# Start-up of the first feed-forward block: gain loading, finer hand-off of the first two weight pieces, and early TensorE activity

A Trainium2 kernel in raw Bass, reviewed for correctness before it was run.

## The reference

~~~python
import jax, jax.numpy as jnp
from jax import lax
import numpy as np
D_MODEL = 2048
BATCH = 1
SEQ = 256
DEPTH = 1
MLA_HEADS = 8
MLA_Q_RANK = 512
MLA_KV_RANK = 256
MLA_NOPE_DIM = 128
MLA_ROPE_DIM = 64
MLA_V_DIM = 128
MLA_QK_DIM = MLA_NOPE_DIM + MLA_ROPE_DIM
MLA_Q_BLOCK = 128
MOBA_HEADS = 8
MOBA_HEAD_DIM = 128
MOBA_BLOCK = 256
MOBA_TOPK = 3
MOBA_Q_CHUNK = 32
MLA_WIDTH = MLA_HEADS * MLA_V_DIM
MOBA_WIDTH = MOBA_HEADS * MOBA_HEAD_DIM
MIX_WIDTH = MLA_WIDTH + MOBA_WIDTH
IN_SPLITS = (MLA_Q_RANK, MLA_KV_RANK, MLA_ROPE_DIM, MOBA_WIDTH, MOBA_WIDTH, MOBA_WIDTH)
IN_PROJ_DIM = sum(IN_SPLITS)
FFN_DIM = 5632
ROPE_THETA = 10000.0
NORM_EPS = 1e-6
NEG_INF = -1e30
kernel_name = "hymba_mla_moba_macaron_block"
def rms_norm(x, g):
    xf = x.astype(jnp.float32)
    y = xf * lax.rsqrt(jnp.mean(xf * xf, axis=-1, keepdims=True) + NORM_EPS)
    return (y * g.astype(jnp.float32)).astype(x.dtype)
def rope_tables(seq, dim):
    inv = 1.0 / (ROPE_THETA ** (jnp.arange(0, dim, 2, dtype=jnp.float32) / dim))
    ang = jnp.arange(seq, dtype=jnp.float32)[:, None] * inv[None, :]
    return jnp.cos(ang), jnp.sin(ang)
def apply_rope(x, cos, sin):
    half = x.shape[-1] // 2
    x1, x2 = x[..., :half], x[..., half:]
    c = cos.astype(x.dtype)
    s = sin.astype(x.dtype)
    return jnp.concatenate([x1 * c - x2 * s, x2 * c + x1 * s], axis=-1)
def swiglu(x, w_gate, w_up, w_down):
    return (jax.nn.silu(x @ w_gate) * (x @ w_up)) @ w_down
def mla_attention(c_q, c_kv, k_rope_raw, g_q, g_kv, w_uq, w_ukv):
    B, S, _ = c_q.shape
    H = MLA_HEADS
    q = (rms_norm(c_q, g_q) @ w_uq).reshape(B, S, H, MLA_QK_DIM).transpose(0, 2, 1, 3)
    kv = (rms_norm(c_kv, g_kv) @ w_ukv).reshape(B, S, H, MLA_NOPE_DIM + MLA_V_DIM).transpose(0, 2, 1, 3)
    q_nope, q_pe = q[..., :MLA_NOPE_DIM], q[..., MLA_NOPE_DIM:]
    k_nope, v = kv[..., :MLA_NOPE_DIM], kv[..., MLA_NOPE_DIM:]
    cos, sin = rope_tables(S, MLA_ROPE_DIM)
    q_pe = apply_rope(q_pe, cos, sin)
    k_pe = apply_rope(k_rope_raw[:, None], cos, sin)
    q = jnp.concatenate([q_nope, q_pe], axis=-1)
    k = jnp.concatenate([k_nope, jnp.broadcast_to(k_pe, (B, H, S, MLA_ROPE_DIM))], axis=-1)
    scale = MLA_QK_DIM ** -0.5
    nq = S // MLA_Q_BLOCK
    qb = q.reshape(B, H, nq, MLA_Q_BLOCK, MLA_QK_DIM).transpose(2, 0, 1, 3, 4)
    key_pos = jnp.arange(S)
    def block(args):
        qi, i = args
        s = jnp.einsum('bhqd,bhkd->bhqk', qi, k).astype(jnp.float32) * scale
        qpos = i * MLA_Q_BLOCK + jnp.arange(MLA_Q_BLOCK)
        s = jnp.where(key_pos[None, :] <= qpos[:, None], s, NEG_INF)
        p = jax.nn.softmax(s, axis=-1).astype(v.dtype)
        return jnp.einsum('bhqk,bhkd->bhqd', p, v)
    out = lax.map(block, (qb, jnp.arange(nq)))
    return out.transpose(1, 0, 3, 2, 4).reshape(B, S, H * MLA_V_DIM)
def moba_attention(q, k, v):
    B, S, _ = q.shape
    H, D, L = MOBA_HEADS, MOBA_HEAD_DIM, MOBA_BLOCK
    q = q.reshape(B, S, H, D).transpose(0, 2, 1, 3)
    k = k.reshape(B, S, H, D).transpose(0, 2, 1, 3)
    v = v.reshape(B, S, H, D).transpose(0, 2, 1, 3)
    cos, sin = rope_tables(S, D)
    q = apply_rope(q, cos, sin)
    k = apply_rope(k, cos, sin)
    nb = -(-S // L)
    pad = nb * L - S
    kp = jnp.pad(k, ((0, 0), (0, 0), (0, pad), (0, 0)))
    vp = jnp.pad(v, ((0, 0), (0, 0), (0, pad), (0, 0)))
    kb = kp.reshape(B, H, nb, L, D)
    vb = vp.reshape(B, H, nb, L, D)
    k_mean = jnp.mean(kb.astype(jnp.float32), axis=3)
    gate = jnp.einsum('bhsd,bhnd->bhsn', q.astype(jnp.float32), k_mean)
    q_blk = jnp.arange(S) // L
    past = jnp.arange(nb)[None, :] < q_blk[:, None]
    gate = jnp.where(past, gate, NEG_INF)
    n_sel = max(1, min(MOBA_TOPK, nb - 1))
    _, sel = lax.top_k(gate, n_sel)
    sel_valid = jnp.arange(n_sel)[None, :] < q_blk[:, None]
    gather = jax.vmap(jax.vmap(lambda blocks, idx: blocks[idx]))
    scale = D ** -0.5
    nc = S // MOBA_Q_CHUNK
    def chunk(c):
        t0 = c * MOBA_Q_CHUNK
        qc = lax.dynamic_slice_in_dim(q, t0, MOBA_Q_CHUNK, axis=2)
        idx = lax.dynamic_slice_in_dim(sel, t0, MOBA_Q_CHUNK, axis=2)
        valid = lax.dynamic_slice_in_dim(sel_valid, t0, MOBA_Q_CHUNK, axis=0)
        kg = gather(kb, idx)
        vg = gather(vb, idx)
        own0 = (t0 // L) * L
        k_own = lax.dynamic_slice_in_dim(kp, own0, L, axis=2)
        v_own = lax.dynamic_slice_in_dim(vp, own0, L, axis=2)
        s_sel = jnp.einsum('bhqd,bhqkld->bhqkl', qc, kg).astype(jnp.float32) * scale
        s_sel = jnp.where(valid[None, None, :, :, None], s_sel, NEG_INF)
        s_sel = s_sel.reshape(B, H, MOBA_Q_CHUNK, n_sel * L)
        s_own = jnp.einsum('bhqd,bhld->bhql', qc, k_own).astype(jnp.float32) * scale
        qpos = t0 + jnp.arange(MOBA_Q_CHUNK)
        kpos = own0 + jnp.arange(L)
        s_own = jnp.where(kpos[None, :] <= qpos[:, None], s_own, NEG_INF)
        p = jax.nn.softmax(jnp.concatenate([s_sel, s_own], axis=-1), axis=-1).astype(v.dtype)
        p_sel = p[..., :n_sel * L].reshape(B, H, MOBA_Q_CHUNK, n_sel, L)
        p_own = p[..., n_sel * L:]
        return (jnp.einsum('bhqkl,bhqkld->bhqd', p_sel, vg)
                + jnp.einsum('bhql,bhld->bhqd', p_own, v_own))
    out = lax.map(chunk, jnp.arange(nc))
    return out.transpose(1, 0, 3, 2, 4).reshape(B, S, H * D)
def setup_inputs(seed: int = 0) -> dict:
    key = jax.random.key(seed)
    ks = jax.random.split(key, 24)
    def w(k, fan_in, fan_out):
        return jax.random.normal(k, (DEPTH, fan_in, fan_out), jnp.float32) * fan_in ** -0.5
    def g(k, n):
        return 1.0 + 0.02 * jax.random.normal(k, (DEPTH, n), jnp.float32)
    return {
        "x": jax.random.normal(ks[0], (BATCH, SEQ, D_MODEL), jnp.float32),
        "ffn1_pre_g": g(ks[1], D_MODEL),
        "ffn1_w_gate": w(ks[2], D_MODEL, FFN_DIM),
        "ffn1_w_up": w(ks[3], D_MODEL, FFN_DIM),
        "ffn1_w_down": w(ks[4], FFN_DIM, D_MODEL),
        "ffn1_post_g": g(ks[5], D_MODEL),
        "mix_pre_g": g(ks[6], D_MODEL),
        "w_in": w(ks[7], D_MODEL, IN_PROJ_DIM),
        "mla_q_norm_g": g(ks[8], MLA_Q_RANK),
        "mla_kv_norm_g": g(ks[9], MLA_KV_RANK),
        "mla_w_uq": w(ks[10], MLA_Q_RANK, MLA_HEADS * MLA_QK_DIM),
        "mla_w_ukv": w(ks[11], MLA_KV_RANK, MLA_HEADS * (MLA_NOPE_DIM + MLA_V_DIM)),
        "mla_out_g": g(ks[12], MLA_WIDTH),
        "moba_out_g": g(ks[13], MOBA_WIDTH),
        "w_out": w(ks[14], MIX_WIDTH, D_MODEL),
        "mix_post_g": g(ks[15], D_MODEL),
        "ffn2_pre_g": g(ks[16], D_MODEL),
        "ffn2_w_gate": w(ks[17], D_MODEL, FFN_DIM),
        "ffn2_w_up": w(ks[18], D_MODEL, FFN_DIM),
        "ffn2_w_down": w(ks[19], FFN_DIM, D_MODEL),
        "ffn2_post_g": g(ks[20], D_MODEL),
    }
def reference(x, ffn1_pre_g, ffn1_w_gate, ffn1_w_up, ffn1_w_down, ffn1_post_g,
              mix_pre_g, w_in, mla_q_norm_g, mla_kv_norm_g, mla_w_uq, mla_w_ukv,
              mla_out_g, moba_out_g, w_out, mix_post_g,
              ffn2_pre_g, ffn2_w_gate, ffn2_w_up, ffn2_w_down, ffn2_post_g):
    cuts = list(np.cumsum(IN_SPLITS)[:-1])
    for l in range(DEPTH):
        h = swiglu(rms_norm(x, ffn1_pre_g[l]), ffn1_w_gate[l], ffn1_w_up[l], ffn1_w_down[l])
        x = x + 0.5 * rms_norm(h, ffn1_post_g[l])
        u = rms_norm(x, mix_pre_g[l])
        c_q, c_kv, k_rope, q_m, k_m, v_m = jnp.split(u @ w_in[l], cuts, axis=-1)
        a = mla_attention(c_q, c_kv, k_rope, mla_q_norm_g[l], mla_kv_norm_g[l],
                          mla_w_uq[l], mla_w_ukv[l])
        m = moba_attention(q_m, k_m, v_m)
        y = jnp.concatenate([rms_norm(a, mla_out_g[l]), rms_norm(m, moba_out_g[l])], axis=-1) @ w_out[l]
        x = x + rms_norm(y, mix_post_g[l])
        h = swiglu(rms_norm(x, ffn2_pre_g[l]), ffn2_w_gate[l], ffn2_w_up[l], ffn2_w_down[l])
        x = x + 0.5 * rms_norm(h, ffn2_post_g[l])
    return x
_drawn_inputs = setup_inputs
def setup_inputs(seed=0):
    import zlib
    import numpy as np
    out = dict(_drawn_inputs(seed))
    spreads = {}
    factors = {'ffn1_pre_g': 3.056,
     'ffn1_post_g': 4.423,
     'mla_q_norm_g': 6.387,
     'mla_kv_norm_g': 4.056,
     'mla_out_g': 22.667,
     'moba_out_g': 21.73,
     'mix_post_g': 10.629,
     'ffn2_pre_g': 19.875,
     'ffn2_post_g': 35.069}
    for name, (base, spread) in spreads.items():
        noise = np.random.default_rng([zlib.crc32(name.encode()), seed]).standard_normal(out[name].shape)
        drawn = base * np.exp(spread * noise) if base else spread * noise
        out[name] = __import__('jax').numpy.asarray(drawn.astype(out[name].dtype))
    for name, factor in factors.items():
        out[name] = (out[name] * factor).astype(out[name].dtype)
    return out
~~~

## The kernel before

This version passed the check below.

Parts that the change does not touch are left out, as marked.

~~~python
from collections import namedtuple
from contextlib import ExitStack
import numpy as np
import concourse.bass as bass
from concourse import mybir
P = 128
TILES = 2
TOKENS = P * TILES
D = 2048
DC = D // P
FFN = 5632
FB = 256
N_FB = FFN // FB
FC = FFN // P
HEADS = 8
HD = 128
ROPE = 64
Q_RANK, KV_RANK = 512, 256
QC, KVC = Q_RANK // P, KV_RANK // P
BANK = 512
RAW = 4
PIECE = 2048
ALIGN_PAD = 1920
EPS = 1e-6
MASKED = -1e30
MOBA_SCALE = float(HD) ** -0.5
MLA_SCALE = float(HD + ROPE) ** -0.5
IN_BLOCKS, UQ_BLOCKS, UKV_BLOCKS, OUT_BLOCKS = 8, 4, 4, 4
LAT = KV_RANK + ROPE
UQ_WIDTH = 2 * (HD + ROPE)
GU1 = 0
DOWN1 = GU1 + 4 * N_FB
IN = DOWN1 + FC
UQ = IN + 4 * IN_BLOCKS
UKV = UQ + UQ_BLOCKS
OUT = UKV + UKV_BLOCKS
GU2 = OUT + 4 * OUT_BLOCKS
DOWN2 = GU2 + 4 * N_FB
PIECES = DOWN2 + FC
HALF = FC // 2
B_GU1 = 0
B_IN = B_GU1 + N_FB
B_UQ = B_IN + IN_BLOCKS
B_UKV = B_UQ + UQ_BLOCKS
B_OUT = B_UKV + UKV_BLOCKS
B_GU2 = B_OUT
T_GU1 = 0
T_CQ = T_GU1 + N_FB
T_CKV = T_CQ + 1
T_QK = T_CKV + 1
T_UQ = T_QK + 4
T_UKV = T_UQ + UQ_BLOCKS
# ... lines 53 to 55 left out
G_Q, G_KV = 4 * DC, 4 * DC + QC
G_ROWS = 4 * DC + QC + KVC
VAR_STEPS, LAST_SUMS = 2 * (1 + 2 + 1 + 1 + 1 + 1 + 1 + OUT_BLOCKS + 1 + 1), 28
MOBA_TAB, MLA_TAB = 3 * HD // 2, 3 * ROPE // 2
(R_PRE1, R_POST1, R_PRE_MIX, R_Q, R_KV, R_MOBA, R_MLA, R_POST_MIX, R_PRE2, R_POST2) = range(10)
ALU = mybir.AluOpType
ACT = mybir.ActivationFunctionType
# ... lines 63 to 68 left out
def build_layer(nc, x, xT_in, stream, gains, post_gains, rope, out):
    ctx = ExitStack()
    with ctx:
        def sb(name, shape, dt=F32, stack=ctx):
            return stack.enter_context(nc.sbuf_tensor(name, shape, dt))
        def sem(name):
            return ctx.enter_context(nc.semaphore(name))
# ... lines 76 to 112 left out
        with ExitStack() as s:
            lat = sb("lat", [P, TILES, Q_RANK + KV_RANK + ROPE], F32, s)
        masked = sb("masked", [P, 2, 3 * P])
        probsT = sb("probsT", [P, 2, 3 * P])
        sb("lat_pad", [P, 128])
        turn_in = sb("turn_in", [P, TILES, BANK])
        rot_a = sb("rot_a", [P, BANK])
        rot_b = sb("rot_b", [P, BANK])
        tab_r = sb("tab_r", [P, TILES, MOBA_TAB])
        gain_row = sb("gain_row", [P, D])
        ident = sb("ident", [P, P])
        mask = sb("mask", [P, 2 * P])
        gain_in = sb("gain_in", [G_ROWS, P])
        gain = sb("gain", [P, G_ROWS])
        tab = sb("tab", [P, TILES, MOBA_TAB + MLA_TAB])
        probs = sb("probs", [P, 2, 3 * P])
        sumsq = sb("sumsq", [P, TILES, 4])
        var = sb("var", [P, 10, TILES])
        rs = sb("rs", [P, 10, TILES])
        minus_half = sb("minus_half", [P, TILES])
        peak = sb("peak", [P, 2, TILES])
        shift = sb("shift", [P, 2, TILES])
        total = sb("total", [P, 2, TILES])
        rtotal = sb("rtotal", [P, 2, TILES])
        junk_mix = probs[:, 0, 0:256].bitcast(BF16)
        banks = ctx.enter_context(nc.psum_tensor("banks", [P, 8, BANK], F32))
        xT_landed = [sem(f"xT_landed{k}") for k in range(4)]
        rows_landed = [sem(f"rows_landed{t}") for t in range(TILES)]
        gains_landed = sem("gains_landed")
        tab_landed = sem("tab_landed")
        gain_row_landed = sem("gain_row_landed")
        raw_landed = [sem(f"raw_landed{s}") for s in range(RAW)]
        stored = sem("stored")
        zeroed = sem("zeroed")
        consts_made = sem("consts_made")
        gains_turned = sem("gains_turned")
        gains_kept = sem("gains_kept")
        hi_ready = sem("hi_ready")
        lo_ready = sem("lo_ready")
        hid_hi_ready = sem("hid_hi_ready")
        piece_used = sem("piece_used")
        tile0_done = sem("tile0_done")
        rows_ready = sem("rows_ready")
        quad_turned = sem("quad_turned")
        act_hi_ready = sem("act_hi_ready")
        act_ready = sem("act_ready")
        squared = sem("squared")
        var_ready = sem("var_ready")
        rs_ready = sem("rs_ready")
        silu_ready = sem("silu_ready")
        taken = sem("taken")
        turned = sem("turned")
        kept = sem("kept")
        tab_scaled = sem("tab_scaled")
        rot_step = sem("rot_step")
        pe_rows = sem("pe_rows")
        lat_hi_ready = sem("lat_hi_ready")
        lat_ready = sem("lat_ready")
        first_landed = sem("first_landed")
        first_hi_ready = sem("first_hi_ready")
        first_lo_ready = sem("first_lo_ready")
        y_scaled = sem("y_scaled")
        last_bank_done = sem("last_bank_done")
        last_hid_ready = sem("last_hid_ready")
        last_hi_ready = sem("last_hi_ready")
        last_lo_ready = sem("last_lo_ready")
        last_var_ready = sem("last_var_ready")
        last_rs_ready = sem("last_rs_ready")
        scores_ready = sem("scores_ready")
        peaked = sem("peaked")
        shifted = sem("shifted")
        probs_ready = sem("probs_ready")
        probs_turned = sem("probs_turned")
# ... lines 186 to 195 left out
        def tile_of(t):
            return slice(t * P, (t + 1) * P)
        def quarter(k):
            return slice(k * BANK, (k + 1) * BANK)
        def down_banks(half, t):
            return ((6, 0), (2, 4))[half][t]
        def turn_at(turn, k, j):
# ... lines 203 to 214 left out
        def _(sp):
            def raw_free(pc):
                if not (isinstance(pc.index, int) and pc.index < RAW):
                    sp.wait_ge(lo_ready, pc.index - RAW + 1)
            def load(pc, width=PIECE):
                raw_free(pc)
                sp.dma_start(raw[:, pc.slot, 0:width], stream[bass.ds(pc.index, 1), :, 0:width]
                             .rearrange("o p n -> (o p) n")).then_inc(raw_landed[pc.slot], 16)
            def load_from(first, end):
                with sp.Fori(0, (end - first) // RAW) as i:
                    for n in range(RAW):
                        load(piece(first + n, i, RAW))
            def load_gain_row(n, uses):
                sp.wait_ge(y_scaled, uses)
                sp.dma_start(gain_row[:, :], post_gains[n, :].partition_broadcast(P)).then_inc(gain_row_landed, 16)
            sp.dma_start(raw[:, 0, 0:PIECE // 2], stream[0, :, 0:PIECE // 2]).then_inc(first_landed, 16)
            for n in range(RAW):
                if n:
                    load(piece(n))
                sp.dma_start(xT[:, 4 * n:4 * n + 4, :], xT_in[:, 4 * n:4 * n + 4, :]).then_inc(xT_landed[n], 16)
                if n == 0:
                    sp.dma_start(raw[:, 0, PIECE // 2:], stream[0, :, PIECE // 2:]).then_inc(raw_landed[0], 16)
            for n in range(RAW, 2 * RAW):
                load(piece(n))
# ... lines 239 to 250 left out
            for n in range(UKV_BLOCKS):
                load(piece(UKV + n), KVC * BANK)
            load_from(OUT, GU2 + 4)
            load_gain_row(2, 4 + 2 * OUT_BLOCKS)
            load_from(GU2 + 4, PIECES)
            for t in range(TILES):
                for k in range(4):
                    sp.wait_ge(rows_ready, 24 + 4 * t + k + 1)
                    sp.dma_start(out_dram[:, t, quarter(k)], rows[:, t, quarter(k)]).then_inc(stored, 16)
            sp.wait_ge(stored, 16 * 4 * TILES)
        @block.gpsimd
        def _(pool):
            nc.gpsimd.memset(ident[:, :], 0.0)
            nc.gpsimd.memset(mask[:, :], 0.0)
            nc.gpsimd.memset(minus_half[:, :], -0.5).then_inc(zeroed, 1)
            pool.wait_ge(zeroed, 1)
            nc.gpsimd.affine_select(out=ident[:, :], in_=ident[:, :], compare_op=ALU.not_equal, fill=1.0,
                                    base=0, pattern=[[-1, P]], channel_multiplier=1)
            nc.gpsimd.affine_select(out=mask[:, P:2 * P], in_=mask[:, P:2 * P], compare_op=ALU.is_ge,
                                    fill=MASKED, base=0, pattern=[[-1, P]], channel_multiplier=1)\
              .then_inc(consts_made, 1)
            steps, sums = [0], [0]
            def step(ins):
                ins.then_inc(var_ready, 1)
                steps[0] += 1
                pool.wait_ge(var_ready, steps[0])
# ... lines 277 to 307 left out
        def _(act):
            def take_high(pc, width=PIECE):
                act.wait_ge(raw_landed[pc.slot], 16 * (pc.fills + 1))
                if not (isinstance(pc.index, int) and pc.index < 2):
                    act.wait_ge(piece_used, pc.index - 1)
                nc.scalar.activation(w_hi[:, pc.split, 0:width], raw[:, pc.slot, 0:width], ACT.Copy)\
                  .then_inc(hi_ready, 1)
            def turn_high(turn, k, chunks=range(4)):
                if turn == 0:
                    act.wait_ge(xT_landed[k], 16)
                else:
                    act.wait_ge(quad_turned, 4 * (turn - 1) + k + 1)
                for j in chunks:
                    c = 4 * k + j
                    nc.scalar.activation(act_split(turn, c)[0], turned_chunk(turn, c), ACT.Copy,
                                         scale=gain[:, DC * turn + c:DC * turn + c + 1]).then_inc(act_hi_ready, 1)
            squares = [0]
            def square(of, scratch, tile, col):
# ... lines 326 to 330 left out
            def gate(stage, b, parity):
                first, job = (B_GU1, R_PRE1) if stage == GU1 else (B_GU2, R_PRE2)
                if not (isinstance(b, int) and b == 0):
                    act.wait_ge(taken, 2 * first + 2 * b)
                for t in range(TILES):
                    nc.scalar.activation(silu[:, t, :], result(parity, t)[:, 0:FB], ACT.Silu,
                                         scale=rs[:, job, t:t + 1]).then_inc(silu_ready, 1)
            def keep_hidden(stage, b):
                first = T_GU1 if stage == GU1 else T_GU2
                act.wait_ge(turned, first + b + 1)
                nc.scalar.copy(hidT[:, bass.ds(2 * b, 2), :],
                               banks[:, 4, :].rearrange("p (c n) -> p c n", c=2)).then_inc(kept, 1)
            def gate_up(stage, turn):
                turn_high(turn, 0)
                if turn == 0:
                    act.wait_ge(raw_landed[0], 16)
                    nc.scalar.activation(w_hi[:, 0, PIECE // 2:], raw[:, 0, PIECE // 2:], ACT.Copy)\
                      .then_inc(hi_ready, 1)
                    take_high(piece(stage + 1))
                turn_high(turn, 1)
                take_high(piece(stage + 2))
                turn_high(turn, 2)
                if turn:
                    take_high(piece(stage + 3))
                turn_high(turn, 3)
                if turn == 0:
                    for t in range(TILES):
                        take_high(piece(stage + 3 + t))
                        act.wait_ge(rows_landed[t], 16)
                        square(rows[:, t, :], junk[:, :], t, 0)
                    take_high(piece(stage + 5))
                else:
# ... lines 363 to 365 left out
                    take_high(piece(stage + 5))
                act.wait_ge(rs_ready, rs_of(R_PRE1 if stage == GU1 else R_PRE2))
                gate(stage, 0, 0)
                take_high(piece(stage + 6))
# ... lines 370 to 378 left out
            def take_high_down(pc, n):
                act.wait_ge(raw_landed[pc.slot], 16 * (pc.fills + 1))
                act.wait_ge(piece_used, pc.index - 1)
                nc.scalar.activation(w_hi[:, pc.split, :], raw[:, pc.slot, :], ACT.Copy).then_inc(hi_ready, 1)
                nc.scalar.copy(hid_split[:, pc.split, 0], hidT[:, bass.ds(2 * n, 2), :]).then_inc(hid_hi_ready, 1)
            def square_down(stage, half):
                done = (half + 1) * HALF
                for t in range(TILES):
# ... lines 387 to 392 left out
            def take_high_last(pc):
                act.wait_ge(piece_used, pc.index - 1)
                nc.scalar.copy(hid_split[:, pc.split, 0], hidT[:, FC - 2:FC, :]).then_inc(last_hid_ready, 1)
                act.wait_ge(raw_landed[pc.slot], 16 * (pc.fills + 1))
                for j in range(2):
                    cols = slice(j * D // 2, (j + 1) * D // 2)
                    nc.scalar.activation(w_hi[:, pc.split, cols], raw[:, pc.slot, cols], ACT.Copy)                      .then_inc(last_hi_ready, 1)
            def square_last():
                for t in range(TILES):
# ... lines 402 to 431 left out
            def latent_high(first, chunks, bank, g):
                for c in range(chunks):
                    nc.scalar.activation(lat_hi[:, first + c, :],
                                         banks[:, bank + c // 2, (c % 2) * TOKENS:(c % 2 + 1) * TOKENS],
                                         ACT.Copy, scale=gain[:, g + c:g + c + 1]).then_inc(lat_hi_ready, 1)
            def square_latent(tiles_taken, cols, col):
                act.wait_ge(taken, tiles_taken)
                for t in range(TILES):
# ... lines 440 to 453 left out
            def mix_in():
# ... lines 455 to 475 left out
                latent_high(QC, KVC, 6, G_KV)
                nc.scalar.copy(k2pT[:, :, :], banks[:, 7, :].rearrange("p (v n) -> p v n", v=2)).then_inc(kept, 1)
                with act.Fori(0, 2) as n:
                    for e in range(2):
# ... lines 480 to 482 left out
                for i in range(4):
                    take_high(piece(IN + 28 + i))
            def take_high_half(pc, half):
                cols = slice(half * PIECE // 2, (half + 1) * PIECE // 2)
                if half == 0:
                    act.wait_ge(raw_landed[pc.slot], 16 * (pc.fills + 1))
                    act.wait_ge(piece_used, pc.index - 1)
                ins = nc.scalar.activation(w_hi[:, pc.split, cols], raw[:, pc.slot, cols], ACT.Copy)
                if half == 1:
                    ins.then_inc(hi_ready, 1)
            def latent_up():
                uq_width = QC * 2 * (HD + ROPE)
# ... lines 495 to 522 left out
            def keep_probs(u):
                a = u % 2
                act.wait_ge(probs_turned, u + 1)
                if u >= 2:
                    act.wait_ge(head_ready, u - 1)
                nc.scalar.copy(probsT[:, a, :], banks[:, 2 + a, 0:3 * P]).then_inc(probs_kept, 1)
            def square_heads(half, t):
                act.wait_ge(head_out, (half + 1) * HEADS)
                square(heads[:, t, half * D // 2:(half + 1) * D // 2], rot_a[:, :].bitcast(BF16), t, half)
            def attention():
# ... lines 533 to 556 left out
            def mix_out():
                take_high(piece(OUT + 2))
                turn_high(2, 2)
                take_high(piece(OUT + 3))
                turn_high(2, 3)
                for n in range(1, OUT_BLOCKS):
                    take_high(piece(OUT + 4 * n))
                    take_high(piece(OUT + 4 * n + 1))
                    square_out(n - 1)
                    take_high(piece(OUT + 4 * n + 2))
                    take_high(piece(OUT + 4 * n + 3))
                take_high(piece(GU2))
                square_out(OUT_BLOCKS - 1)
                take_high(piece(GU2 + 1))
            act.dma_start(gain_in[:, :], gains).then_inc(gains_landed, 16)
            act.wait_ge(first_landed, 16)
            nc.scalar.activation(w_hi[:, 0, 0:PIECE // 2], raw[:, 0, 0:PIECE // 2], ACT.Copy)\
              .then_inc(first_hi_ready, 1)
            act.wait_ge(gains_turned, 1)
            nc.scalar.copy(gain[:, :], banks[:, 7, 256:256 + G_ROWS]).then_inc(gains_kept, 1)
            act.wait_ge(gains_kept, 1)
            gate_up(GU1, 0)
            down(GU1, DOWN1)
            take_high(piece(IN))
            square_down(DOWN1, 1)
            take_high(piece(IN + 1))
            mix_in()
            latent_up()
            attention()
            mix_out()
            gate_up(GU2, 3)
            down(GU2, DOWN2)
            take_high_last(piece(PIECES - 1))
            square_last()
        @block.vector
        def _(dve):
            def take_low(pc, width=PIECE):
                dve.wait_ge(hi_ready, pc.index + 1)
                nc.vector.tensor_tensor(w_lo[:, pc.split, 0:width], raw[:, pc.slot, 0:width],
                                        w_hi[:, pc.split, 0:width], ALU.subtract).then_inc(lo_ready, 1)
            def turn_low(turn, k, chunks=range(4)):
                for j in chunks:
                    c = 4 * k + j
                    if j % 2 == 0:
                        dve.wait_ge(act_hi_ready, DC * turn + c + 2)
                    nc.vector.scalar_tensor_tensor(
                        out=act_split(turn, c)[1], in0=turned_chunk(turn, c),
                        scalar=gain[:, DC * turn + c:DC * turn + c + 1], in1=act_split(turn, c)[0], op0=ALU.mult, op1=ALU.subtract).then_inc(act_ready, 1)
            def multiply_hidden(stage, b, parity):
                turns, job, before = (T_GU1, R_PRE1, 0) if stage == GU1 else (T_GU2, R_PRE2, N_FB)
                if not (isinstance(b, int) and b == 0):
                    dve.wait_ge(turned, turns + b)
                for t in range(TILES):
                    dve.wait_ge(silu_ready, b * 2 + (2 * before + t + 1))
                    nc.vector.scalar_tensor_tensor(
                        out=hid[:, t, :], in0=result(parity, t)[:, FB:], scalar=rs[:, job, t:t + 1],
                        in1=silu[:, t, :], op0=ALU.mult, op1=ALU.mult).then_inc(taken, 1)
            def add_residual(job, turn, scale_last, following=None):
                def add(k, t):
                    if k == 0:
# ... lines 617 to 619 left out
                    nc.vector.scalar_tensor_tensor(
                        out=rows[:, t, quarter(k)], in0=scaled[:, t, quarter(k)], scalar=rs[:, job, t:t + 1],
                        in1=rows[:, t, quarter(k)], op0=ALU.mult, op1=ALU.add).then_inc(rows_ready, 1)
                for k in range(4):
                    for t in range(TILES):
# ... lines 625 to 634 left out
            def take_low_last(pc):
# ... lines 636 to 638 left out
                for j in range(2):
                    cols = slice(j * D // 2, (j + 1) * D // 2)
                    dve.wait_ge(last_hi_ready, j + 1)
                    nc.vector.tensor_tensor(w_lo[:, pc.split, cols], raw[:, pc.slot, cols], w_hi[:, pc.split, cols],
                                            ALU.subtract).then_inc(last_lo_ready, 1)
            def finish():
                def add_part(t, n):
# ... lines 646 to 650 left out
                    nc.vector.tensor_tensor(scaled[:, t, quarter(2 + n)], banks[:, down_banks(1, t) + n, :],
                                            gain_row[:, quarter(2 + n)], ALU.mult).then_inc(y_scaled, 1)
                def add(t, k):
                    nc.vector.scalar_tensor_tensor(
                        out=rows[:, t, quarter(k)], in0=scaled[:, t, quarter(k)], scalar=rs[:, R_POST2, t:t + 1],
                        in1=rows[:, t, quarter(k)], op0=ALU.mult, op1=ALU.add).then_inc(rows_ready, 1)
                dve.wait_ge(var_ready, VAR_STEPS)
                for t in range(TILES):
# ... lines 659 to 664 left out
            def gate_up(stage):
                take_low(piece(stage + 4))
                take_low(piece(stage + 5))
                dve.wait_ge(rs_ready, rs_of(R_PRE1 if stage == GU1 else R_PRE2))
                multiply_hidden(stage, 0, 0)
                take_low(piece(stage + 6))
# ... lines 671 to 677 left out
            def take_low_down(pc, n, hid_base):
                dve.wait_ge(hi_ready, pc.index + 1)
                nc.vector.tensor_tensor(w_lo[:, pc.split, :], raw[:, pc.slot, :], w_hi[:, pc.split, :],
                                        ALU.subtract)
                dve.wait_ge(hid_hi_ready, pc.index - hid_base + 1)
                nc.vector.tensor_tensor(hid_split[:, pc.split, 1], hidT[:, bass.ds(2 * n, 2), :],
                                        hid_split[:, pc.split, 0], ALU.subtract).then_inc(lo_ready, 1)
            def scale_down(half, sums_before, t):
                cols = slice(half * D // 2, (half + 1) * D // 2)
                dve.wait_ge(squared, sums_before + t + 1)
                b = down_banks(half, t)
                nc.vector.tensor_tensor(scaled[:, t, cols], banks[:, b:b + 2, :].rearrange("p b n -> p (b n)"),
                                        gain_row[:, cols], ALU.mult).then_inc(y_scaled, 1)
            def down(gu_stage, stage, sums_before, gain_loads):
                base = DOWN1 if stage == DOWN1 else DOWN2 - FC
# ... lines 693 to 707 left out
                else:
# ... lines 709 to 713 left out
                    take_low_last(piece(PIECES - 1))
            def rotate(to, of, table, n_heads, half):
                def by_head(ap):
                    return ap.rearrange("p (h a d) -> p h a d", h=n_heads, a=2)
# ... lines 718 to 743 left out
            def scale_latent(b, width, at):
                dve.wait_ge(piece_used, IN + 4 * (b + 1))
                for t in range(TILES):
                    nc.vector.tensor_scalar(lat[:, t, at:at + width], result(b, t)[:, 0:width],
                                            rs[:, R_PRE_MIX, t:t + 1], None, ALU.mult).then_inc(taken, 1)
            def latent_low(first, chunks, bank, g):
                for c in range(chunks):
                    if c % 2 == 0:
                        dve.wait_ge(lat_hi_ready, first + c + 2)
                    nc.vector.scalar_tensor_tensor(
                        out=lat_lo[:, first + c, :],
                        in0=banks[:, bank + c // 2, (c % 2) * TOKENS:(c % 2 + 1) * TOKENS],
                        scalar=gain[:, g + c:g + c + 1], in1=lat_hi[:, first + c, :],
                        op0=ALU.mult, op1=ALU.subtract).then_inc(lat_ready, 1)
            def scale_v1(n, parity):
                dve.wait_ge(piece_used, IN + 4 * (7 + n))
                for t in range(TILES):
                    nc.vector.tensor_scalar(v1[:, t, quarter(n)], result(parity, t),
                                            rs[:, R_PRE_MIX, t:t + 1], None, ALU.mult).then_inc(taken, 1)
            def mix_in():
                take_low(piece(IN + 4), 4 * LAT)
# ... lines 765 to 788 left out
                for t in range(TILES):
                    nc.vector.tensor_scalar(tab_r[:, t, :], tab[:, t, 0:MOBA_TAB], rs[:, R_PRE_MIX, t:t + 1],
                                            None, ALU.mult).then_inc(tab_scaled, 1)
                latent_low(QC, KVC, 6, G_KV)
                dve.wait_ge(tab_scaled, 2)
# ... lines 794 to 817 left out
            def split_kv2(j):
                dve.wait_ge(turned, T_UKV + j)
                dve.wait_ge(piece_used, UKV + j + 1)
                for t in range(TILES):
# ... lines 822 to 824 left out
                    nc.vector.tensor_scalar(v2[:, t, 2 * j * HD:(2 * j + 2) * HD].rearrange("p (h n) -> p h n", h=2),
                                            of[:, :, HD:], rs[:, R_KV, t:t + 1], None, ALU.mult).then_inc(taken, 1)
            def latent_up():
                uq_width = QC * 2 * (HD + ROPE)
                dve.wait_ge(rs_ready, rs_of(R_KV))
                for t in range(TILES):
                    nc.vector.tensor_scalar(tab_q[:, t, :], tab[:, t, MOBA_TAB:], rs[:, R_Q, t:t + 1],
                                            None, ALU.mult).then_inc(tab_scaled, 1)
                take_low(piece(UQ), uq_width)
                take_low(piece(UQ + 1), uq_width)
# ... lines 835 to 873 left out
            def divide_head(u):
# ... lines 875 to 881 left out
                ins.then_inc(head_out, 1)
            def take_low_half(pc, half):
                cols = slice(half * PIECE // 2, (half + 1) * PIECE // 2)
                dve.wait_ge(hi_ready, pc.index + 1)
                ins = nc.vector.tensor_tensor(w_lo[:, pc.split, cols], raw[:, pc.slot, cols],
                                              w_hi[:, pc.split, cols], ALU.subtract)
                if half == 1:
                    ins.then_inc(lo_ready, 1)
            def scale_heads(k):
                for t in range(TILES):
# ... lines 892 to 925 left out
                for n in range(1, OUT_BLOCKS):
                    take_low(piece(OUT + 4 * n))
                    take_low(piece(OUT + 4 * n + 1))
                    for t in range(TILES):
                        scale_out(n - 1, t)
                    take_low(piece(OUT + 4 * n + 2))
                    take_low(piece(OUT + 4 * n + 3))
                take_low(piece(GU2))
            def scale_out(n, t):
                dve.wait_ge(squared, 16 + 2 * n + t + 1)
                nc.vector.tensor_tensor(scaled[:, t, quarter(n)], result(n, t), gain_row[:, quarter(n)],
                                        ALU.mult).then_inc(y_scaled, 1)
            dve.wait_ge(first_hi_ready, 1)
            nc.vector.tensor_tensor(w_lo[:, 0, 0:PIECE // 2], raw[:, 0, 0:PIECE // 2], w_hi[:, 0, 0:PIECE // 2],
                                    ALU.subtract).then_inc(first_lo_ready, 1)
            dve.wait_ge(gains_kept, 1)
            turn_low(0, 0)
            dve.wait_ge(hi_ready, 1)
            nc.vector.tensor_tensor(w_lo[:, 0, PIECE // 2:], raw[:, 0, PIECE // 2:], w_hi[:, 0, PIECE // 2:],
                                    ALU.subtract).then_inc(lo_ready, 1)
            take_low(piece(GU1 + 1))
            turn_low(0, 1)
            take_low(piece(GU1 + 2))
            turn_low(0, 2)
            turn_low(0, 3)
            take_low(piece(GU1 + 3))
            gate_up(GU1)
            down(GU1, DOWN1, 2, 1)
            take_low(piece(IN))
            add_residual(R_POST1, 1, lambda t: scale_down(1, 4, t), IN)
            mix_in()
            latent_up()
            attention()
            mix_out()
# ... lines 960 to 964 left out
        def _(pe):
# ... lines 966 to 969 left out
            def turn(n_turn, k):
                source = heads if n_turn == 2 else rows
                if n_turn != 2 and k >= 2:
                    pe.wait_ge(act_ready, DC * n_turn + 4 * (k - 1))
                if n_turn == 2 and k == 1:
                    pe.wait_ge(peaked, 2 * HEADS)
                if n_turn == 2 and k == 3:
                    pe.wait_ge(act_ready, DC * n_turn + 8)
                for t in range(TILES):
                    pe.wait_ge(rows_ready, 8 * (n_turn - 1) + 2 * k + t + 1)
                    for j in range(4):
                        c = 4 * k + j
                        mm = nc.tensor.transpose(turn_at(n_turn, k, j)[:, tile_of(t)],
                                                 source[:, t, c * P:(c + 1) * P], ident[:, :])
                mm.then_inc(quad_turned, 1)
            def dense_piece(pc, i, blk, parity, width=BANK, n_turn=None):
                halves = isinstance(pc.index, int) and pc.index == 0
                if halves:
                    pe.wait_ge(first_lo_ready, 1)
                else:
                    pe.wait_ge(lo_ready, pc.index + 1)
                if i == 0 and not (isinstance(blk, int) and blk in (B_GU1, B_GU1 + 1)):
                    pe.wait_ge(taken, blk * 2 - 2)
                rhs_hi, rhs_lo = cut(w_hi, pc.split, 4, width), cut(w_lo, pc.split, 4, width)
                for j in range(4):
                    c = 4 * i + j
                    if halves and j == 2:
                        pe.wait_ge(lo_ready, 1)
                    if n_turn is not None:
                        pe.wait_ge(act_ready, DC * n_turn + c + 1)
                    for t in range(TILES):
                        mm = three_passes(result(parity, t)[:, 0:width], act_hi[:, c, tile_of(t)],
                                          act_lo[:, c, tile_of(t)], rhs_hi[:, j, :], rhs_lo[:, j, :],
                                          start=(c == 0), stop=(c == DC - 1))
                mm.then_inc(piece_used, 1)
            def first_block(at, blk, n_turn):
                if n_turn:
                    turn(n_turn, 0)
                    turn(n_turn, 1)
                dense_piece(piece(at), 0, blk, 0, BANK, n_turn)
                if n_turn:
# ... lines 1011 to 1026 left out
            def gate_up(stage, n_turn):
# ... lines 1028 to 1033 left out
                with pe.Fori(0, (N_FB - 2) // 2) as n:
                    for e in range(2):
                        for i in range(4):
                            dense_piece(piece(stage + 8 + 4 * e + i, n, 8), i, n * 2 + (blocks + 2 + e), e)
                            if i == 1:
                                turn_hidden(stage, n * 2 + (1 + e))
            def down_piece(pc, half, first=False):
                pe.wait_ge(lo_ready, pc.index + 1)
                rhs_hi, rhs_lo = cut(w_hi, pc.split, 2, D // 2), cut(w_lo, pc.split, 2, D // 2)
                for t in range(TILES):
# ... lines 1044 to 1075 left out
            def last_pieces(before, last):
                def passes(pc, t, n, j):
# ... lines 1078 to 1083 left out
                    return mm
                pe.wait_ge(lo_ready, before.index + 1)
                for n in range(2):
                    for j in range(2):
# ... lines 1088 to 1141 left out
            def latent_block(pc, blk, first, chunks, rhs, width):
                pe.wait_ge(lo_ready, pc.index + 1)
                pe.wait_ge(taken, 2 * blk - 2)
                rhs_hi, rhs_lo = rhs
# ... lines 1146 to 1209 left out
            def weigh_values(u):
# ... lines 1211 to 1219 left out
                nc.tensor.matmul(banks[:, 4 + a, P:2 * P], probsT[:, a, 2 * P:], values[:, 1, cols],
                                 start=False, stop=True).then_inc(head_ready, 1)
            def attention():
                for u in range(3, 2 * HEADS + 3):
# ... lines 1224 to 1232 left out
                    if u == HEADS + 8:
                        turn(2, 1)
            def out_piece(pc, i, n, n_turn=None):
                pe.wait_ge(lo_ready, pc.index + 1)
                rhs_hi, rhs_lo = cut(w_hi, pc.split, 4, BANK), cut(w_lo, pc.split, 4, BANK)
                def chunk(j, t):
# ... lines 1239 to 1256 left out
            def mix_out():
                pe.wait_ge(act_ready, 2 * DC + 4)
                out_piece(piece(OUT), 0, 0)
                turn(2, 2)
                out_piece(piece(OUT + 1), 1, 0, 2)
                turn(2, 3)
                for i in range(2, 4):
                    out_piece(piece(OUT + i), i, 0, 2)
                for n in range(1, OUT_BLOCKS):
                    for i in range(4):
                        if i == 0 and n >= 2:
                            pe.wait_ge(squared, 16 + 2 * (n - 1))
                            pe.wait_ge(y_scaled, 4 + 2 * (n - 1))
                        out_piece(piece(OUT + 4 * n + i), i, n)
            pe.wait_ge(consts_made, 1)
            pe.wait_ge(gains_landed, 16)
            nc.tensor.transpose(banks[:, 7, 256:256 + G_ROWS], gain_in[:, :], ident[0:G_ROWS, 0:G_ROWS])\
              .then_inc(gains_turned, 1)
            pe.wait_ge(gains_kept, 1)
            gate_up(GU1, 0)
            down(GU1, DOWN1)
            mix_in()
            latent_up()
            attention()
            mix_out()
            gate_up(GU2, 3)
            down(GU2, DOWN2)
def rope_tables():
    parts = []
    for dim in (HD, ROPE):
        inv = (np.float32(1.0) / (np.float32(10000.0) ** (np.arange(0, dim, 2, dtype=np.float32) / np.float32(dim))))
# ... lines 1288 to 1312 left out
    return stream
def kernel(**inputs):
    import concourse.bacc as bacc
    from concourse.bass_utils import run_bass_kernel_spmd
    w = {name: np.asarray(a) for name, a in inputs.items()}
    x = np.ascontiguousarray(w["x"])
    gains = [w[n][0] for n in ("ffn1_pre_g", "mix_pre_g", "moba_out_g", "mla_out_g", "ffn2_pre_g",
                               "mla_q_norm_g", "mla_kv_norm_g")]
    arrays = {
        "x": x,
        "x_turned": np.ascontiguousarray(x[0].reshape(TOKENS, DC, P).transpose(2, 1, 0)),
        "weights": lay_out_weights(w),
        "gains": np.concatenate(gains).reshape(G_ROWS, P),
        "post_gains": np.concatenate([w["ffn1_post_g"], w["mix_post_g"], w["ffn2_post_g"]]),
        "rope": rope_tables(),
    }
    nc = bacc.Bacc("TRN2", target_bir_lowering=False, num_devices=1)
    args = [nc.dram_tensor(f"in_{n}", a.shape, F32, kind="ExternalInput").ap() for n, a in arrays.items()]
    args.append(nc.dram_tensor("out_rows", (1, TOKENS, D), F32, kind="ExternalOutput").ap())
    build_layer(nc, *args)
    ins = {f"in_{n}": a for n, a in arrays.items()}
    return run_bass_kernel_spmd(nc, [ins], core_ids=[0]).results[0]["out_rows"]
~~~

## The change

The change shortens the path to the first real matmul. The host lays the gains out already transposed, so one DMA fills `gain` and the TensorE transpose and ScalarE copy disappear. Weight piece 0 is split and handed over a quarter at a time, and piece 1 a half at a time, interleaved with the matching activation chunks, so TensorE can begin on the first chunk. Twenty matmuls on the zeroed half of `mask` keep TensorE busy while the first data arrives, so that its clock is already up.

~~~diff
--- before.py
+++ after.py
@@ -19,8 +19,9 @@
 QC, KVC = Q_RANK // P, KV_RANK // P
 BANK = 512
 RAW = 4
 PIECE = 2048
+WARM = 20
 ALIGN_PAD = 1920
 EPS = 1e-6
 MASKED = -1e30
 MOBA_SCALE = float(HD) ** -0.5
@@ -121,9 +122,8 @@
         tab_r = sb("tab_r", [P, TILES, MOBA_TAB])
         gain_row = sb("gain_row", [P, D])
         ident = sb("ident", [P, P])
         mask = sb("mask", [P, 2 * P])
-        gain_in = sb("gain_in", [G_ROWS, P])
         gain = sb("gain", [P, G_ROWS])
         tab = sb("tab", [P, TILES, MOBA_TAB + MLA_TAB])
         probs = sb("probs", [P, 2, 3 * P])
         sumsq = sb("sumsq", [P, TILES, 4])
@@ -144,10 +144,9 @@
         raw_landed = [sem(f"raw_landed{s}") for s in range(RAW)]
         stored = sem("stored")
         zeroed = sem("zeroed")
         consts_made = sem("consts_made")
-        gains_turned = sem("gains_turned")
-        gains_kept = sem("gains_kept")
+        mask_cleared = sem("mask_cleared")
         hi_ready = sem("hi_ready")
         lo_ready = sem("lo_ready")
         hid_hi_ready = sem("hid_hi_ready")
         piece_used = sem("piece_used")
@@ -168,10 +167,10 @@
         pe_rows = sem("pe_rows")
         lat_hi_ready = sem("lat_hi_ready")
         lat_ready = sem("lat_ready")
         first_landed = sem("first_landed")
-        first_hi_ready = sem("first_hi_ready")
-        first_lo_ready = sem("first_lo_ready")
+        chunk_hi_ready = sem("chunk_hi_ready")
+        chunk_lo_ready = sem("chunk_lo_ready")
         y_scaled = sem("y_scaled")
         last_bank_done = sem("last_bank_done")
         last_hid_ready = sem("last_hid_ready")
         last_hi_ready = sem("last_hi_ready")
@@ -259,10 +258,10 @@
                     sp.dma_start(out_dram[:, t, quarter(k)], rows[:, t, quarter(k)]).then_inc(stored, 16)
             sp.wait_ge(stored, 16 * 4 * TILES)
         @block.gpsimd
         def _(pool):
+            nc.gpsimd.memset(mask[:, :], 0.0).then_inc(mask_cleared, 1)
             nc.gpsimd.memset(ident[:, :], 0.0)
-            nc.gpsimd.memset(mask[:, :], 0.0)
             nc.gpsimd.memset(minus_half[:, :], -0.5).then_inc(zeroed, 1)
             pool.wait_ge(zeroed, 1)
             nc.gpsimd.affine_select(out=ident[:, :], in_=ident[:, :], compare_op=ALU.not_equal, fill=1.0,
                                     base=0, pattern=[[-1, P]], channel_multiplier=1)
@@ -340,15 +339,29 @@
                 act.wait_ge(turned, first + b + 1)
                 nc.scalar.copy(hidT[:, bass.ds(2 * b, 2), :],
                                banks[:, 4, :].rearrange("p (c n) -> p c n", c=2)).then_inc(kept, 1)
             def gate_up(stage, turn):
-                turn_high(turn, 0)
                 if turn == 0:
-                    act.wait_ge(raw_landed[0], 16)
-                    nc.scalar.activation(w_hi[:, 0, PIECE // 2:], raw[:, 0, PIECE // 2:], ACT.Copy)\
-                      .then_inc(hi_ready, 1)
-                    take_high(piece(stage + 1))
-                turn_high(turn, 1)
+                    for j in range(4):
+                        if j == 0:
+                            act.wait_ge(first_landed, 16)
+                        elif j == 2:
+                            act.wait_ge(raw_landed[0], 16)
+                        nc.scalar.activation(w_hi[:, 0, quarter(j)], raw[:, 0, quarter(j)], ACT.Copy)\
+                          .then_inc(chunk_hi_ready if j < 3 else hi_ready, 1)
+                        if j == 0:
+                            act.wait_ge(gains_landed, 16)
+                        turn_high(turn, 0, (j,))
+                    act.wait_ge(raw_landed[1], 16)
+                    for half in range(2):
+                        cols = slice(half * PIECE // 2, (half + 1) * PIECE // 2)
+                        nc.scalar.activation(w_hi[:, 1, cols], raw[:, 1, cols], ACT.Copy)\
+                          .then_inc(hi_ready if half else chunk_hi_ready, 1)
+                        if half == 0:
+                            turn_high(turn, 1, (0, 1))
+                else:
+                    turn_high(turn, 0)
+                turn_high(turn, 1, range(4) if turn else (2, 3))
                 take_high(piece(stage + 2))
                 turn_high(turn, 2)
                 if turn:
                     take_high(piece(stage + 3))
@@ -567,15 +580,9 @@
                     take_high(piece(OUT + 4 * n + 3))
                 take_high(piece(GU2))
                 square_out(OUT_BLOCKS - 1)
                 take_high(piece(GU2 + 1))
-            act.dma_start(gain_in[:, :], gains).then_inc(gains_landed, 16)
-            act.wait_ge(first_landed, 16)
-            nc.scalar.activation(w_hi[:, 0, 0:PIECE // 2], raw[:, 0, 0:PIECE // 2], ACT.Copy)\
-              .then_inc(first_hi_ready, 1)
-            act.wait_ge(gains_turned, 1)
-            nc.scalar.copy(gain[:, :], banks[:, 7, 256:256 + G_ROWS]).then_inc(gains_kept, 1)
-            act.wait_ge(gains_kept, 1)
+            act.dma_start(gain[:, :], gains).then_inc(gains_landed, 16)
             gate_up(GU1, 0)
             down(GU1, DOWN1)
             take_high(piece(IN))
             square_down(DOWN1, 1)
@@ -596,9 +603,11 @@
                                         w_hi[:, pc.split, 0:width], ALU.subtract).then_inc(lo_ready, 1)
             def turn_low(turn, k, chunks=range(4)):
                 for j in chunks:
                     c = 4 * k + j
-                    if j % 2 == 0:
+                    if turn == 0 and k == 0:
+                        dve.wait_ge(act_hi_ready, j + 1)
+                    elif j % 2 == 0:
                         dve.wait_ge(act_hi_ready, DC * turn + c + 2)
                     nc.vector.scalar_tensor_tensor(
                         out=act_split(turn, c)[1], in0=turned_chunk(turn, c),
                         scalar=gain[:, DC * turn + c:DC * turn + c + 1], in1=act_split(turn, c)[0], op0=ALU.mult, op1=ALU.subtract).then_inc(act_ready, 1)
@@ -934,18 +943,25 @@
             def scale_out(n, t):
                 dve.wait_ge(squared, 16 + 2 * n + t + 1)
                 nc.vector.tensor_tensor(scaled[:, t, quarter(n)], result(n, t), gain_row[:, quarter(n)],
                                         ALU.mult).then_inc(y_scaled, 1)
-            dve.wait_ge(first_hi_ready, 1)
-            nc.vector.tensor_tensor(w_lo[:, 0, 0:PIECE // 2], raw[:, 0, 0:PIECE // 2], w_hi[:, 0, 0:PIECE // 2],
-                                    ALU.subtract).then_inc(first_lo_ready, 1)
-            dve.wait_ge(gains_kept, 1)
-            turn_low(0, 0)
-            dve.wait_ge(hi_ready, 1)
-            nc.vector.tensor_tensor(w_lo[:, 0, PIECE // 2:], raw[:, 0, PIECE // 2:], w_hi[:, 0, PIECE // 2:],
-                                    ALU.subtract).then_inc(lo_ready, 1)
-            take_low(piece(GU1 + 1))
-            turn_low(0, 1)
+            for j in range(4):
+                if j < 3:
+                    dve.wait_ge(chunk_hi_ready, j + 1)
+                else:
+                    dve.wait_ge(hi_ready, 1)
+                nc.vector.tensor_tensor(w_lo[:, 0, quarter(j)], raw[:, 0, quarter(j)], w_hi[:, 0, quarter(j)],
+                                        ALU.subtract).then_inc(chunk_lo_ready if j < 3 else lo_ready, 1)
+                turn_low(0, 0, (j,))
+            for half in range(2):
+                cols = slice(half * PIECE // 2, (half + 1) * PIECE // 2)
+                if half == 0:
+                    dve.wait_ge(chunk_hi_ready, 4)
+                else:
+                    dve.wait_ge(hi_ready, 2)
+                nc.vector.tensor_tensor(w_lo[:, 1, cols], raw[:, 1, cols], w_hi[:, 1, cols],
+                                        ALU.subtract).then_inc(lo_ready if half else chunk_lo_ready, 1)
+                turn_low(0, 1, (2 * half, 2 * half + 1))
             take_low(piece(GU1 + 2))
             turn_low(0, 2)
             turn_low(0, 3)
             take_low(piece(GU1 + 3))
@@ -982,20 +998,24 @@
                         mm = nc.tensor.transpose(turn_at(n_turn, k, j)[:, tile_of(t)],
                                                  source[:, t, c * P:(c + 1) * P], ident[:, :])
                 mm.then_inc(quad_turned, 1)
             def dense_piece(pc, i, blk, parity, width=BANK, n_turn=None):
-                halves = isinstance(pc.index, int) and pc.index == 0
-                if halves:
-                    pe.wait_ge(first_lo_ready, 1)
-                else:
+                early = pc.index if isinstance(pc.index, int) and pc.index < 2 else None
+                if early is None:
                     pe.wait_ge(lo_ready, pc.index + 1)
                 if i == 0 and not (isinstance(blk, int) and blk in (B_GU1, B_GU1 + 1)):
                     pe.wait_ge(taken, blk * 2 - 2)
                 rhs_hi, rhs_lo = cut(w_hi, pc.split, 4, width), cut(w_lo, pc.split, 4, width)
                 for j in range(4):
                     c = 4 * i + j
-                    if halves and j == 2:
+                    if early == 0 and j < 3:
+                        pe.wait_ge(chunk_lo_ready, j + 1)
+                    elif early == 0:
                         pe.wait_ge(lo_ready, 1)
+                    elif early == 1 and j == 0:
+                        pe.wait_ge(chunk_lo_ready, 4)
+                    elif early == 1 and j == 2:
+                        pe.wait_ge(lo_ready, 2)
                     if n_turn is not None:
                         pe.wait_ge(act_ready, DC * n_turn + c + 1)
                     for t in range(TILES):
                         mm = three_passes(result(parity, t)[:, 0:width], act_hi[:, c, tile_of(t)],
@@ -1267,13 +1287,12 @@
                         if i == 0 and n >= 2:
                             pe.wait_ge(squared, 16 + 2 * (n - 1))
                             pe.wait_ge(y_scaled, 4 + 2 * (n - 1))
                         out_piece(piece(OUT + 4 * n + i), i, n)
+            pe.wait_ge(mask_cleared, 1)
+            for _ in range(WARM):
+                nc.tensor.matmul(banks[:, 5, 0:P], mask[:, 0:P], mask[:, 0:P], start=True, stop=True)
             pe.wait_ge(consts_made, 1)
-            pe.wait_ge(gains_landed, 16)
-            nc.tensor.transpose(banks[:, 7, 256:256 + G_ROWS], gain_in[:, :], ident[0:G_ROWS, 0:G_ROWS])\
-              .then_inc(gains_turned, 1)
-            pe.wait_ge(gains_kept, 1)
             gate_up(GU1, 0)
             down(GU1, DOWN1)
             mix_in()
             latent_up()
@@ -1321,9 +1340,9 @@
     arrays = {
         "x": x,
         "x_turned": np.ascontiguousarray(x[0].reshape(TOKENS, DC, P).transpose(2, 1, 0)),
         "weights": lay_out_weights(w),
-        "gains": np.concatenate(gains).reshape(G_ROWS, P),
+        "gains": np.ascontiguousarray(np.concatenate(gains).reshape(G_ROWS, P).T),
         "post_gains": np.concatenate([w["ffn1_post_g"], w["mix_post_g"], w["ffn2_post_g"]]),
         "rope": rope_tables(),
     }
     nc = bacc.Bacc("TRN2", target_bir_lowering=False, num_devices=1)
~~~

## The check

The check is the build for the chip, then a run in the instruction-level simulator with its race detector on. The run must end, and the outputs must be finite and agree with the reference within bounds. The ways it can end:

A. it passes
B. a data race: two accesses to the same memory (SBUF, PSUM or DRAM) that nothing orders, a PSUM bank conflict among them
C. a semaphore race: a wait that different increments can meet, or an increment or clear that is not ordered with a wait and can change what the wait sees
D. deadlock or hang: instructions wait on each other for ever, whether the build finds the cycle, the simulator stops, or the run times out
E. NaN or inf turns up in an output or on the way
F. wrong values: finite, but they differ from the reference by more than the check allows
G. a read of memory that was never written or still holds another tile's data, or an access out of bounds
H. the build refuses the kernel: no space, an operand or instruction that the hardware rules do not allow, or a check of the builder such as low-precision accumulation
I. the chip stops the program with an error

## The review, before the run

**Gain load.** The host array is now `reshape(G_ROWS, P).T`, shape [128, 70], and it matches `gain` [P, G_ROWS]. The concatenated gains have 2048·3 + 1024·2 + 512 + 256 = 8960 = 70·128 elements. Entry [p, r] is the value that the old transpose produced.

ScalarE waits `gains_landed` for 16 before its first `turn_high`. VectorE no longer waits for gains itself. It reads `gain` in `turn_low` only after `act_hi_ready`, which ScalarE raises after that wait. VectorE already reads `raw` and `xT` under the same kind of transitive order.

**Removed `gains_kept` waits.** They also ordered ScalarE and VectorE after `consts_made`. Neither engine shows an early use of `ident` or `mask`. Attention work follows TensorE results, and TensorE still waits `consts_made`. Bank 7 needs no protection now, because nothing is parked there.

**Piece 0 counts.**
- ScalarE raises `chunk_hi_ready` to 1, 2, 3 for quarters 0 to 2 and `hi_ready` to 1 for quarter 3.
- VectorE waits exactly those values, then raises `chunk_lo_ready` to 1, 2, 3 and `lo_ready` to 1.
- TensorE waits `chunk_lo_ready` at `j + 1` for j < 3 and `lo_ready` 1 for j = 3.
- Quarters 0 and 1 are columns 0 to 1023, covered by `first_landed`. Quarters 2 and 3 come after `raw_landed[0]`.

**Piece 1 counts.**
- Half 0 takes `chunk_hi_ready` and `chunk_lo_ready` to 4, and half 1 takes `hi_ready` and `lo_ready` to 2.
- TensorE waits 4 at j = 0 and `lo_ready` 2 at j = 2, which matches chunks 0–1 and 2–3.
- `take_high(piece(stage + 2))` then makes `hi_ready` 3, which is what `take_low(piece(GU1 + 2))` expects.
- Each of these semaphores is raised in order by one engine, so no wait can be met by a different increment.

**Activation chunks.** For k = 0, VectorE waits `act_hi_ready` at j + 1. The old pairwise wait of c + 2 is avoided there. For k = 1 it waits 6 and 8, and ScalarE reaches 6 after chunks (0, 1) and 8 after (2, 3). Each chunk is produced once. For later turns, `range(4) if turn else (2, 3)` leaves the old sequence.

**Progress.** ScalarE waits only on DMAs until `take_high(piece(stage + 2))`, which needs `piece_used` 1. That needs VectorE's four quarters and four low chunks, all fed by earlier ScalarE work. There is no cycle.

**Reuse of `raw` and splits.** SP reloads slot 0 at `lo_ready` 1 and slot 1 at `lo_ready` 2. Both are raised by the last part of the piece, and earlier parts precede it in VectorE order. Every low part waited for its high part, so ScalarE's reads and its `raw_landed` waits are covered too. `w_hi` split 0 is rewritten only after `piece_used` 1.

**Early matmuls.** They read `mask[:, 0:P]` after `mask_cleared`. The later `affine_select` touches only `mask[:, P:2 * P]`, so the read is initialised and disjoint. The operands are fp32 and 128×128, and the output fits one bank.

They write only bank 5, with `start=True`. No other engine touches bank 5 at that time in the shown code, and later TensorE writes follow in program order. The Trainium skill's PSUM page says the `first_mm` flag clears written-bits over the whole bank, on the quadrants the matmul writes. No accumulation group is open there yet, and a later group's starting matmul clears them again.

**Pool.** The `mask` memset moves first. `zeroed` is still raised by the last memset and waited on before either select.

**Build.** `gain_in` goes, which shifts later buffers by 512 bytes and frees space. It lies after the `lat` overlay (6656 bytes against 3072 + 3072 + 512), so that aliasing is unchanged. Loop name `_` inside `def _(pe)` is only a local.

**Least trust.** The bank 5 warm-up deserves the least trust, because `result` and `turn_at` are not shown. Next is any hidden use of the removed `gains_kept` or `first_lo_ready`. Nothing visible suggests either is a problem.

A 93%, B 2%, C 1%, D 1%, E 0.5%, F 0.5%, G 0.5%, H 1%, I 0.5%

Forecast: A.

## The result

The version passed the check. It also gave the right result on a Trainium2 chip.

## Which parts matter

Each of these was run through the same check:

- the change without its part at lines 263 to 350 (from `nc.gpsimd.memset(ident[:, :], 0.0)`) of the kernel before: failed with a data race ("RaceCondition: Single-core race (core 0) / READ(gain) without proper synchronization with prior op WRITE(gain) that updates gains_landed to 16, but this READ only waited on gains_landed >= 0. The prior op is SDMA packets on HWDGE queue of Activation (qActDynamicHW) engines 0,1,2,3,4,5,6,7,8,9,10,11,12,13,14,15 (#0 on engine 0). / Prior Instruction I-441 : ACT DMACopy out=[dt.float32@gain_set:[[70, 128], [1, 70]]] in=[dt.float32@in_gains_set:[[70, 128], [1, 70]]] queue=qActDynamicHW mode=Copy oob_is_err=True cce_op=AluOpType.bypass single_packet=False ant")

## Why

The printed run decides one place, the ordering of `gain`. The rest is traced from the code.

**`gain`.** `act.dma_start(gain[:, :], gains).then_inc(gains_landed, 16)` now fills the buffer that the multiplies read. ScalarE orders itself after it in `gate_up` with `act.wait_ge(gains_landed, 16)`, ahead of the first `turn_high(turn, 0, (j,))`. VectorE has no gains wait left. Its first read of `gain`, in `turn_low`, follows `dve.wait_ge(act_hi_ready, j + 1)`, and ScalarE raises `act_hi_ready` only after its own wait.

With the part at lines 263 to 350 left out, the check failed with a race between READ(gain) and the DMA. The message says the read "only waited on gains_landed >= 0". That part holds the rewritten ScalarE `gate_up`, and so the only wait on `gains_landed` that the printed code of the new version shows. Issuing the DMA from ScalarE's own queue did not order ScalarE's later reads after it.

**Layout.** The message prints the DMA as `[[70, 128], [1, 70]]` on both sides: 128 rows of 70. That agrees with the host's `.reshape(G_ROWS, P).T` and with `gain` as [P, G_ROWS]. Without `.T` the host array would be 70 rows of 128 and would no longer match (not run).

**Piece 0.** ScalarE raises `chunk_hi_ready` to 1, 2, 3 and then `hi_ready` to 1. VectorE waits for those values and raises `chunk_lo_ready` to 1, 2, 3 and then `lo_ready` to 1. TensorE waits `j + 1` for the first three chunks and `lo_ready` 1 for the last.

**Piece 1.** The halves bring the chunk semaphores to 4 and then `hi_ready` and `lo_ready` to 2. TensorE waits 4 at `j == 0` and 2 at `j == 2`.

**Reuse of `raw`.** For pieces 0 and 1 `lo_ready` still rises once per piece, on the last part. SP's `sp.wait_ge(lo_ready, pc.index - RAW + 1)` therefore still means that the whole piece has been read. Had every quarter raised `lo_ready`, SP could have reloaded slot 0 after the first quarter, while the other three were still to be read (not run).

**Progress.** In code order, ScalarE issues all of its piece 0 and piece 1 work before `take_high(piece(stage + 2))`, which waits `piece_used` 1. VectorE's low parts need only that earlier work. TensorE's first piece needs those low parts, `mask_cleared` and `consts_made`. Nothing in that chain waits for the later ScalarE step.

**Early matmuls.** Pool writes `mask` first, with `.then_inc(mask_cleared, 1)`, and TensorE waits for it. Afterwards Pool changes only `mask[:, P:2 * P]`, while the matmuls read `mask[:, 0:P]`. Without the wait the read would be unordered with the memset (not run). The matmuls have `start=True` and write only bank 5, and TensorE's later work comes after them in program order.

**Not settled.** No run isolates the chunk hand-off, the bank 5 matmuls or the dropped `gains_kept` waits. The left-out part also holds the new ScalarE side of the hand-off and Pool's `.then_inc(mask_cleared, 1)`, so that version was broken in more than one way. Without it nothing raises `chunk_hi_ready` or `mask_cleared`, and VectorE and TensorE would stall at their waits for them. What the check reported was the race on `gain`.

## On a chip

The version also gave the right result on a Trainium2 chip, so correctness on that run is not left open. What neither result shows is whether the twenty early matmuls raise the clock in time: the Trainium skill's page on TensorE describes a free-running activity window of about 3.4 µs, and no timing is printed here.

## The review in hindsight

The forecast was right. The step that the left-out run bears on is the one under Gain load: "ScalarE waits `gains_landed` for 16 before its first `turn_high`", followed by the observation that VectorE reads `gain` only after `act_hi_ready`, "which ScalarE raises after that wait". The run with the part at lines 263 to 350 left out failed on this ordering, a read of `gain` against the DMA that raises `gains_landed`.

The counts for the quarters and halves were worked out with numbers for all three engines. The reload of `raw` was tied to the last part of each piece. Both follow from the printed lines.

The review gave bank 5 the least trust because `result` and `turn_at` are not printed. No run tests that place alone; the pass agrees with the review's reading of it. No real flaw shows in the review.

## What to carry to other kernels

When a DMA takes over from a chain of engine steps in filling a buffer, look for the wait that replaces the old chain, and check every reader against it, directly or through a semaphore raised after it. The run without the part that holds ScalarE's wait shows that issuing the DMA from an engine's own queue does not order a later read of the buffer. The Trainium skill's page on DMA says the same of completion: only the full semaphore increment means that the data has landed.
